# A change to a kernel

A Trainium2 kernel in Tile. Each change is traced through the code before it is run; then its result is given, and at the end why.

## The inputs

From the reference program:

~~~python
D_MODEL = 1024
BATCH = 1
SEQ = 1024
DEPTH = 2
DEC_BATCH = 8
DEC_SEQ = 8
PAST_LEN = 8192
PAGE_SIZE = 128
N_MIXERS = 2
N_HGRN = (DEPTH + 1) // 2
N_RWKV = DEPTH // 2
MIX_W = D_MODEL
HG_HEADS = 8
HG_DK = MIX_W // HG_HEADS
HG_DV = MIX_W // HG_HEADS
HG_CHUNK = 64
RW_N = 64
RW_HEADS = MIX_W // RW_N
RW_DECAY_LORA = 64
RW_ICL_LORA = 64
RW_VRES_LORA = 32
RW_LNX_EPS = 64e-5
MEM_LEN = 256
X_HEADS = 4
X_DH = 128
CROSS_W = X_HEADS * X_DH
BRANCH_W = MIX_W + CROSS_W
IN_COLS = 3 * MIX_W + CROSS_W + BRANCH_W
NORM_EPS = 1e-6
LOG_FLOOR = 1e-30
kernel_name = 'hgrn2_rwkv7_memxattn_decode_step'
F32 = jnp.float32
_first_inputs = setup_inputs
_narrow_inputs = setup_inputs
~~~

The reference program's inputs, by name, type and shape:

~~~text
x_prompt: float32 [1, 1024, 1024]
x_sample: float32 [8, 8, 1024]
mem_prompt: float32 [1, 256, 1024]
state_hgrn: float32 [1, 8, 8, 128, 128]
state_rwkv: float32 [1, 8, 16, 64, 64]
state_shift: float32 [1, 8, 1024]
cache_mem_k: float32 [2, 8, 256, 4, 128]
cache_mem_v: float32 [2, 8, 256, 4, 128]
norm_g: float32 [2, 1024]
w_in: float32 [2, 1024, 5120]
w_out: float32 [2, 1536, 1024]
mem_norm_g: float32 [2, 1024]
w_mem_kv: float32 [2, 1024, 1024]
hg_lb: float32 [1, 1024]
hg_onorm_g: float32 [1, 128]
rw_mu: float32 [1, 5, 1024]
rw_w0: float32 [1, 1024]
rw_w1: float32 [1, 1024, 64]
rw_w2: float32 [1, 64, 1024]
rw_a0: float32 [1, 1024]
rw_a1: float32 [1, 1024, 64]
rw_a2: float32 [1, 64, 1024]
rw_v0: float32 [0, 1024]
rw_v1: float32 [0, 1024, 32]
rw_v2: float32 [0, 32, 1024]
rw_kk: float32 [1, 1024]
rw_ka: float32 [1, 1024]
rw_rk: float32 [1, 16, 64]
rw_lnx_g: float32 [1, 1024]
rw_lnx_b: float32 [1, 1024]
final_g: float32 [1024]
~~~

## The kernel

This version passes the check below. Parts that the changes do not touch are left out, as marked.

~~~python
import math
from contextlib import ExitStack
import concourse.bass as bass
import concourse.tile as tile
from concourse import mybir
from concourse.masks import make_identity
from concourse._compat import with_exitstack
F32 = mybir.dt.float32
F32R = mybir.dt.float32r
I32 = mybir.dt.int32
AF = mybir.ActivationFunctionType
ALU = mybir.AluOpType
AX = mybir.AxisListType
PSUM = bass.MemoryType.PSUM
# ... lines 15 to 17 left out
NB = 8
LS = 8
TS = NB * LS
# ... lines 21 to 30 left out
GS = 8
XB = [2, 2]
OWB = 5
WHERE = dict(s="s", ec="a", ecs="a", S0="l", S1="l", yv="l", o4="l", Q0="q", Q1="q", BK0="b", BK1="b")
WHERE |= {t: "t" for t in ("Ld", "Lu", "L16", "pd", "XN", "XP", "XM")}
PARTS = dict(p="pre", c="score", t="tokens", i="inverse", m="merge")
PLAN, PLAN2 = [[(x[0], int(x[1:])) for x in l.split()] for l in (
    "x0 g0 x2 x1 g1 x3 s0 g2 g3 s1 g4 g7 p0 g5 c0 s2 s3", "t0 i0 m0 p1 g6 g8 g9 g10 g11")]
SIN = 0
EM = "sss"
ENG = dict(wm="gpsimd", um="gpsimd", vb="gpsimd", om="gpsimd", oa="gpsimd", bk0="gpsimd", bk1="vector", arA="gpsimd", arR="gpsimd", bx="vector", de="vector", ys="gpsimd", yr="vector", arC="gpsimd", sm="gpsimd", sa="vector", snm="vector", sna="vector", bkt="scalar", xm="scalar", ye="scalar")
WV = (3, 8)
WD = False
DLO = False
# ... lines 45 to 51 stand in the diff
HPS = dict(g=2, x=1, l=1, o=2, z=2)
LB = 1
OWA = 8
KS = [0, 1, 2, 3, 8, 9, 10, 11, 4, 5, 6, 7]
RB = 4
RW = 16
XH = 4
MEM = 256
INC = 5120
BW = 1536
EPS = 1e-6
CAP = 69.07755279
EXTOP = 60 * math.log(2.0)
QS = 128 ** -0.5
# ... lines 66 to 69 left out
def setup(ctx, tc, g):
# ... lines 71 to 84 left out
    g.ident = c.tile([128, 128], F32, name="ident")
    make_identity(nc, g.ident)
# ... lines 87 to 92 left out
    vp = es.enter_context(tc.tile_pool(name="vrp", bufs=1))
# ... lines 94 to 113 left out
    nc.tensor.transpose(pv[:, :128], vr, g.ident)
    g.vec = c.tile([128, 128], F32, name="vec")
    nc.vector.tensor_copy(g.vec, pv[:, :128])
    sh = vp.tile([64, 128], F32, name="sh")
    nc.sync.dma_start(out=sh, in_=g.state_shift[0].rearrange("b (k p) -> (b k) p", p=128))
    pv = g.psm.tile([128, 64], F32, name="psh", tag="m")
    nc.tensor.transpose(pv, sh, g.ident[:64, :64])
# ... lines 121 to 123 left out
    nc.vector.tensor_scalar(g.omu, g.vec[:, g.vo["mu"]:g.vo["mu"] + 48], -1.0, 1.0, op0=ALU.mult, op1=ALU.add)
# ... lines 125 to 127 left out
def pool(g, name, bufs, side="left"):
    return g.tc.tile_pool(name=name, bufs=bufs, side=side, reuse_waits="tile")
# ... lines 130 to 138 left out
def rstd_of(g, ss, n, scale, eps, p=128, sm=None):
# ... lines 140 to 142 left out
    nc.vector.tensor_scalar(v[:p, :n], ss, scale, eps, op0=ALU.mult, op1=ALU.add)
# ... lines 144 to 149 left out
    nc.vector.scalar_tensor_tensor(y[:p, :n], t[:p, :n], 1.5, y[:p, :n], op0=ALU.add, op1=ALU.mult)
# ... lines 151 to 157 left out
def split(g, hi, lo, src, ehi="act", elo="pool"):
    nc = g.nc
    if ehi == "act":
        nc.scalar.activation(hi, src, AF.Copy)
# ... lines 162 to 183 left out
        ps = g.psg.tile([128, 512], F32, name="pg", tag="g")
# ... lines 185 to 188 left out
def gemm_ko(g, w, xh, xl, evac):
# ... lines 190 to 192 left out
    ps = [g.psg.tile([128, 512], F32, name="pg", tag="g") for _ in PCS]
# ... lines 194 to 199 left out
def build_hT(g, xsrc, layer, hi, lo, sp):
    nc = g.nc
    gb = g.vec[:, g.vo["ng"] + layer * KT:g.vo["ng"] + (layer + 1) * KT]
    for i in range(NTT):
# ... lines 204 to 209 left out
        for b in range(2):
            ps = g.psm.tile([128, 4, 128], F32, name="pt", tag="m")
            for j in range(4):
                k = 4 * b + j
                nc.tensor.transpose(ps[:, j, :p], xs[:p, 128 * k:128 * k + 128], g.ident[:p, :p])
            nc.vector.tensor_tensor(h[:, 4 * b:4 * b + 4, :p], ps[:, :, :p],
                                    gb[:, 4 * b:4 * b + 4, None].to_broadcast([128, 4, p]), op=ALU.mult)
        sl = (slice(None), slice(None), slice(128 * i, 128 * i + p))
        split(g, hi[sl], lo[sl], h[:, :, :p], elo="dve")
def memory_kv(g, mp, sp, kT0, v0):
    nc = g.nc
    xs = [sp("mxs")[:, :D] for _ in range(2)]
# ... lines 222 to 226 left out
    for layer in range(2):
# ... lines 228 to 230 left out
        for i in range(2):
            h = sp("mx")[:, :D].rearrange("p (k t) -> p k t", t=128)
            for b in range(2):
                ps = g.psm.tile([128, 4, 128], F32, name="pt", tag="m")
                for j in range(4):
                    k = 4 * b + j
                    nc.tensor.transpose(ps[:, j, :], xs[i][:, 128 * k:128 * k + 128], g.ident)
                nc.vector.tensor_tensor(h[:, 4 * b:4 * b + 4], ps, gb[:, 4 * b:4 * b + 4, None].to_broadcast([128, 4, 128]),
# ... lines 239 to 241 left out
        ops.append((mh, ml))
    for layer in range(2):
# ... lines 244 to 250 left out
        for j in range(8):
            w = load_w(g, mp, g.w_mem_kv[layer, :, 128 * j:128 * j + 128], 128, elo="dve", raws=3)
            dst = kT[:, j, :] if j < 4 else vT[:, j - 4, :]
            gemm_cm(g, w, lambda k: mh[:, k], lambda k: ml[:, k], [(0, MEM)],
                    lambda ps, t0, n, dst=dst: nc.scalar.activation(dst, ps, AF.Copy))
# ... lines 256 to 266 left out
def softmax_rows(g, pool, ps, nblk, layer, rowmask=None):
    nc = g.nc
    P = pool.tile([128, 2, MEM], F32, name="prob", tag="prob", bufs=XB[layer])
# ... lines 270 to 284 left out
def cross_prompt(g, pool, q, h, kT, v, o, layer):
    nc = g.nc
    ps = g.psx.tile([128, 2, MEM], F32, name="pxs", tag="x")
    for b in range(2):
        nc.tensor.matmul(ps[:, b, :], q[:, 128 * b:128 * b + 128], kT[:, h, :], start=True, stop=True)
    P = softmax_rows(g, pool, ps, 2, layer)
# ... lines 291 to 300 left out
class Cross:
# ... lines 302 to 320 left out
    def sample(self, bs, sp):
        g, nc, pool, layer = self.g, self.g.nc, self.xc, self.layer
        grp, bb, n = bs[0] // 4, bs[0] % 4, len(bs)
        ts = slice(32 * grp, 32 * grp + 32)
        ps = g.psx.tile([128, n, MEM], F32, name="pss", tag="x")
# ... lines 326 to 339 left out
        P = softmax_rows(g, pool, ps, n, layer, g.bmask[:, bb:bb + n])
# ... lines 341 to 364 left out
def hgrn_masks(g, c, tmp):
    nc = g.nc
    si = tmp.tile([128, 32], I32, name="si")
    ti = tmp.tile([128, 32], I32, name="ti")
    xi = tmp.tile([128, 32], I32, name="xi")
    nc.gpsimd.iota(si, pattern=[[0, 32]], base=0, channel_multiplier=1)
    nc.gpsimd.iota(ti, pattern=[[1, 32]], base=0, channel_multiplier=0)
    nc.vector.tensor_scalar(si, si, 31, None, op0=ALU.bitwise_and)
    nc.vector.tensor_tensor(xi, si, ti, op=ALU.bitwise_xor)
# ... lines 374 to 376 left out
    nc.vector.tensor_tensor(u, ti, si, op=ALU.is_ge)
    nc.vector.tensor_scalar(a, xi, 2, None, op0=ALU.is_lt)
    base = c.tile([128, 32], F32, name="mbase")
# ... lines 380 to 387 left out
    nc.gpsimd.iota(ci, pattern=[[0, 4], [1, 64]], base=0, channel_multiplier=0)
    nc.gpsimd.iota(cb, pattern=[[1, 4], [0, 64]], base=0, channel_multiplier=0)
# ... lines 390 to 397 left out
        nc.gpsimd.iota(pi, pattern=[[0, 8]], base=0, channel_multiplier=1)
        nc.gpsimd.iota(bi, pattern=[[1, 8]], base=0, channel_multiplier=0)
# ... lines 400 to 504 left out
def hgrn_head(g, hd, wp, xh, xl, h2, hq, mbase, mlev, att, atts, oT):
# ... lines 506 to 535 left out
    S = hgrn_half(g, hd, 0, h2, own, mbase, mlev, qk[0], zn[0], lt[0], vv[0], att[0], None, oT[0], None)
    gemm_cm(g, w, xh, xl, HPCS[1:], ev_f)
    hgrn_half(g, hd, 1, h2, own, mbase, mlev, qk[1], zn[1], lt[1], vv[1], att[1], atts, oT[1], S)
def hgrn_half(g, hd, half, h2, own, mbase, mlev, qk, zn, lt, vv, att, atts, oT, S):
# ... lines 540 to 553 left out
        ps = g.ph["l"].tile([128, 5, 32], F32, name="plev", tag="m")
# ... lines 555 to 560 left out
    ps = diag_mms(kb, q, half)
# ... lines 562 to 565 left out
    dec, at = {1: f}, 0
# ... lines 567 to 570 left out
    two = lambda t: t.rearrange("p (b y) -> p b y", y=2)
# ... lines 572 to 584 left out
        ps = diag_mms(k, q, half and h < 8)
# ... lines 586 to 594 left out
    ps = g.ph["l"].tile([128, 4, 32], F32, name="plev", tag="m")
# ... lines 596 to 604 left out
    ps = g.ph["l"].tile([64, 4, 64], F32, name="plev", tag="m")
# ... lines 606 to 619 left out
    Ss = [S]
    for c in range(4):
        Sn = mt("S", 128)
        if Ss[-1] is None:
            nc.vector.tensor_copy(Sn, pd[:, c, :])
        else:
            nc.vector.scalar_tensor_tensor(Sn, Ss[-1], eb[:, c:c + 1], pd[:, c, :], op0=ALU.mult, op1=ALU.add)
        Ss.append(Sn)
    S = Ss[-1]
# ... lines 629 to 634 left out
    if not half:
        return S
    nc.gpsimd.dma_start(out=g.o_shp[0, 0, hd], in_=S)
    qm = mt("qm", 4, TS)
    nc.vector.tensor_tensor(qm, qe[:, None, 512:].to_broadcast([128, 4, TS]), g.cmask, op=ALU.mult)
    po = g.ph["z"].tile([64, 1, 128], F32, name="pos", tag="m")
    nc.tensor.matmul(po[:, 0, :], atts, vv[:64, 4], start=True, stop=False)
    S0, rs = [], [slice(32 * j, 32 * j + 32) for j in range(2)]
    for j in range(2):
        s0 = mt("S0", 4, 128)
        nc.sync.dma_start(out=s0, in_=g.state_hgrn[0, 4 * j:4 * j + 4, hd].rearrange("b d e -> d b e"))
        S0.append(s0)
    for b in range(4):
        for r, s0 in zip(rs, S0):
# ... lines 649 to 651 left out
    nc.tensor.transpose(pk, ke[:, 512:], g.ident)
    kt = mt("kts", 128, p=64)
    nc.scalar.activation(kt, pk, AF.Copy)
    vx = mt("vx", 4, 128, p=64)
    nc.vector.tensor_tensor(vx, vv[:64, 4:5].to_broadcast([64, 4, 128]),
                            g.bmask[:64, :4, None].to_broadcast([64, 4, 128]), op=ALU.mult)
    pds = [g.ph["z"].tile([128, 4, 128], F32, name="pds", tag="m") for _ in range(2)]
    for r, pd in zip(rs, pds):
        nc.tensor.matmul(pd, kt[r], vx[r], start=True, stop=True)
    for j, (s0, pd) in enumerate(zip(S0, pds)):
        nc.vector.tensor_tensor(s0, s0, ebs[:, 4 * j:4 * j + 4, None].to_broadcast([128, 4, 128]), op=ALU.mult)
        nc.vector.tensor_add(s0, s0, pd)
        nc.gpsimd.dma_start(out=g.o_shs[0, 4 * j:4 * j + 4, hd].rearrange("b d e -> d b e"), in_=s0)
def hgrn_norm_out(g, h2, po, n, p, dst):
# ... lines 666 to 669 left out
    nc.vector.tensor_reduce(ss[:p, :n], sq[:p, :n], axis=AX.X, op=ALU.add)
    r = rstd_of(g, ss[:p, :n], n, 1.0 / 128, EPS, p)
    on = h2.tile([128, 4, 128], F32, name="on", tag="on", bufs=1)
    nc.vector.tensor_tensor(on[:p, :n], po[:p, :n], r[:, :, None].to_broadcast([p, n, 128]), op=ALU.mult)
    pt = g.ph["o" if n > 1 else "z"].tile([128, n, p], F32, name="pot", tag="m")
    for c in range(n):
        nc.tensor.transpose(pt[:, c, :], on[:p, c, :], g.ident[:p, :p])
    nc.scalar.activation(dst, pt.rearrange("p a b -> p (a b)"), AF.Copy, scale=g.onorm)
class NextNorm:
    def __init__(self, g, hpp, tmp):
        nc = g.nc
        self.g, self.tmp = g, tmp
        self.Hp = hpp.tile([128, KT, TP + 1], F32, name="Hp")
        self.Hs = hpp.tile([128, KT, NB, LS + 1], F32, name="Hs")
        nc.vector.memset(self.Hp[:, :, 0:1], 0.0)
        nc.vector.tensor_copy(self.Hs[:, :, :, 0], g.shT.rearrange("p (b k) -> p k b", k=KT))
    def __call__(self, i, p, x, xs):
# ... lines 687 to 689 left out
        for b in range(2):
            ps = g.psm.tile([128, 4, 128], F32, name="pt", tag="m")
            for j in range(4):
                k = 4 * b + j
                nc.tensor.transpose(ps[:, j, :p], xs[:p, 128 * k:128 * k + 128], g.ident[:p, :p])
            gk = gb[:, 4 * b:4 * b + 4, None]
            if i < 8:
                nc.vector.tensor_tensor(Hp[:, 4 * b:4 * b + 4, 1 + 128 * i:129 + 128 * i], ps,
                                        gk.to_broadcast([128, 4, 128]), op=ALU.mult)
            else:
                for j in range(4):
                    nc.vector.tensor_scalar(Hs[:, 4 * b + j, :, 1:], ps[:, j, :64].rearrange("p (b s) -> p b s", s=LS),
                                            gb[:, 4 * b + j:4 * b + j + 1], None, op0=ALU.mult)
    def last_rows(self, tmp):
        g, nc, Hp, Hs = self.g, self.g.nc, self.Hp, self.Hs
        last, lr = tmp[:, :128], tmp[:, 128:]
        nc.vector.memset(last, 0.0)
        nc.vector.tensor_copy(last[:, 0:64].rearrange("p (b k) -> p b k", k=KT), Hs[:, :, :, LS].rearrange("p k b -> p b k"))
        nc.vector.tensor_copy(last[:, 64:72], Hp[:, :, TP])
        ps = g.psm.tile([128, 128], F32, name="pl", tag="m")
        nc.tensor.transpose(ps, last, g.ident)
# ... lines 711 to 743 left out
def out_proj(g, layer, ws, orp, orb, done, first=None, xp=None):
    nc, tc = g.nc, g.tc
    late = None
    for n, i in enumerate(SEQ):
# ... lines 748 to 761 left out
        ps = [g.psm.tile([128, 512], F32, name="pout", tag="m") for _ in range(2)]
# ... lines 763 to 779 left out
def rwkv_masks(g, rc, c):
    nc = g.nc
    BF16 = mybir.dt.bfloat16
    si = c.tile([128, 64], I32, name="rsi")
    ti = c.tile([128, 64], I32, name="rti")
    xi = c.tile([128, 64], I32, name="rxi")
    nc.gpsimd.iota(si, pattern=[[0, 64]], base=0, channel_multiplier=1)
    nc.gpsimd.iota(ti, pattern=[[1, 64]], base=0, channel_multiplier=0)
    nc.vector.tensor_scalar(si, si, 63, None, op0=ALU.bitwise_and)
    nc.vector.tensor_tensor(xi, si, ti, op=ALU.bitwise_xor)
    m = g.rmask = rc.tile([128, 2, 128], F32, name="rm")
    for e in range(2):
        nc.vector.tensor_tensor(m[:, e, 64 - 64 * e:128 - 64 * e], ti, si, op=ALU.is_gt)
        nc.vector.tensor_tensor(m[:, e, 64 * e:64 * e + 64], ti, si, op=ALU.is_ge)
    b = c.tile([128, 64], F32, name="rb")
    nc.vector.tensor_scalar(b, xi, LS, None, op0=ALU.is_lt)
    g.rmask_s = rc.tile([128, 128], F32, name="rms")
    nc.vector.tensor_tensor(g.rmask_s.rearrange("p (a t) -> p a t", a=2), m[:, 0].rearrange("p (a t) -> p a t", a=2),
                            b[:, None, :].to_broadcast([128, 2, 64]), op=ALU.mult)
    g.smask = rc.tile([128, 512], BF16, name="smask")
    nc.vector.memset(g.smask, 1.0)
    nc.vector.memset(g.smask[:, 0:512:64], 0.0)
    g.smask_s = rc.tile([128, 256], BF16, name="smask_s")
    nc.vector.memset(g.smask_s, 1.0)
    nc.vector.memset(g.smask_s[:, 0:256:LS], 0.0)
    g.BKz = [rc.tile([128, 2, 4, 4, 64], F32, name=f"BKz{k}") for k in range(2)]
    for k in range(2):
        for h in range(2):
            nc.gpsimd.memset(g.BKz[k][HV[1 - h], h], 0.0)
    g.Xc = rc.tile([128, 16, 16], F32, name="Xc")
    nc.vector.memset(g.Xc, 0.0)
    nc.vector.memset(g.Xc.rearrange("p r t -> p (r t)")[:, 0:256:17], 1.0)
    g.N1p = rc.tile([128, 16, 32], F32, name="N1p")
    for q in range(4):
        s = slice(32 * q, 32 * q + 32)
        nc.vector.tensor_copy(g.N1p[s], g.ident[s, None, s].to_broadcast([32, 16, 32]))
    g.m16 = rc.tile([128, 32], I32, name="m16")
    nc.gpsimd.iota(g.m16, pattern=[[0, 32]], base=0, channel_multiplier=1)
    nc.vector.tensor_scalar(g.m16, g.m16, 16, 4, op0=ALU.bitwise_and, op1=ALU.logical_shift_right)
    g.bm = rc.tile([128, 2], F32, name="bm")
# ... lines 820 to 825 stand in the diff
    nc.vector.memset(ob, 0.0)
    nc.vector.memset(ob[:64, 0:1], 1.0)
    nc.vector.memset(ob[64:, 1:2], 1.0)
    g.oblk = rc.tile([128, 128], F32R, name="oblk")
    nc.vector.tensor_copy(g.oblk.rearrange("p (h c) -> p h c", h=2), ob[:, :, None].to_broadcast([128, 2, 64]))
    g.c8 = rc.tile([128, 1], F32, name="c8")
    nc.vector.memset(g.c8, 8.0 * math.log(2.0))
    g.omka = rc.tile([128, KT], F32, name="omka")
    nc.vector.tensor_scalar(g.omka, g.vec[:, g.vo["ka"]:g.vo["ka"] + KT], -1.0, 1.0, op0=ALU.mult, op1=ALU.add)
    g.rkb = sp.tile([128, KT, 2], F32, name="rkb")
    nc.vector.tensor_tensor(g.rkb, ob[:, None, :].to_broadcast([128, KT, 2]),
                            g.vec[:, g.vo["rk"]:g.vo["rk"] + KT, None].to_broadcast([128, KT, 2]), op=ALU.mult)
def rwkv_layer(ctx, g, nn, left):
    nc, tc = g.nc, g.tc
# ... lines 840 to 851 left out
    sp = ctx.enter_context(pool(g, "spare", 1, "right"))
    g.bs = sp.tile([128, 9, 16], F32, name="bs")
    rp = es.enter_context(pool(g, "ring", 1, "right"))
    ev = es.enter_context(pool(g, "ev", EV, "right"))
    mxs = ExitStack()
    kc = mxs.enter_context(pool(g, "kc", 1, "right"))
    mx = mxs.enter_context(pool(g, "mx", 2, "right"))
# ... lines 859 to 873 left out
    def parts(k, t0, n):
        t1 = min(t0 + n, TP)
        yield slice(t0, t1), Hp[:, k, 1 + t0:1 + t1], Hp[:, k, t0:t1], lambda t: t
        if t0 + n == T:
            yield slice(TP, T), Hs[:, k, :, 1:], Hs[:, k, :, :LS], lambda t: t.rearrange("p (b s) -> p b s", s=LS)
    def own(x, t0, n, dve=False):
        for k in range(KT):
            for c, h, _, f in parts(k, t0, n):
                split(g, f(x[0](k)[:, c]), f(x[1](k)[:, c]), h, elo="dve" if dve or k % 2 else "pool")
    def blend(m, hs, ls, t0, n):
        for k in range(KT):
            x = mx.tile([128, T], F32, name="xm", tag="xm")
            for c, h, hq, f in parts(k, t0, n):
# ... lines 887 to 890 left out
                nc.vector.scalar_tensor_tensor(f(x[:, c]), hq, vcol(g, "mu", m * KT + k), f(x[:, c]), op0=ALU.mult, op1=ALU.add)
# ... lines 892 to 894 left out
    with pool(g, "lora", LB, "right") as lp:
# ... lines 896 to 905 left out
        for nm, v in (("l1a", omu), ("l1b", muv)):
            sc = wp.tile([128, KT, 2, 64], F32, name="l1s", tag="wraw", bufs=2)
            for z, m in enumerate((1, 4)):
                nc.vector.tensor_tensor(sc[:, :, z], raw[:, :, z], v[:, m * KT:m * KT + KT, None].to_broadcast([128, KT, 64]), op=ALU.mult)
            l1.append(hilo(nm, sc.rearrange("p k z c -> p (k z c)")))
        xh, xl = mix(None)
        ph, pl = ev.tile([128, T], F32R, name="ph", tag="s")[:, :1024].rearrange("p (a k t) -> a p k t", a=2, t=TS)
        for k in range(KT):
            f = lambda t: t[:, k].rearrange("p (b s) -> p b s", s=LS)
            split(g, f(ph), f(pl), Hs[:, k, :, :LS], elo="dve")
# ... lines 916 to 920 left out
        for t0, n in PCS:
# ... lines 922 to 924 left out
            ps, pq = (g.psg.tile([128, 512], F32, name="pg", tag="g") for _ in range(2))
# ... lines 926 to 940 left out
            nc.scalar.activation(nx[:, t0 + 1:t0 + m + 1], pq[:, :m], AF.Copy)
# ... lines 942 to 944 left out
            nc.scalar.activation(t1[HV[0], c], t1[HV[0], c], AF.Tanh)
# ... lines 946 to 961 left out
        outer(g.rw_w2[0], HV[0], HV[1], "w0", g.sgw)
        outer(g.rw_a2[0], HV[1], HV[0], "a0", g.agT)
    kps = ExitStack()
    kp = kps.enter_context(pool(g, "kp", 2, "right"))
    key_consts(g, kc, sp)
    tc.keep_in_program_order(nc.scalar.preload_act_table_set("natural_log_exp_and_others"))
    def proj(col0, cols, xh, xl, dst, fn, after=None, gemm=gemm_ko, raws=2, held=None):
        late = None
        for j in cols:
            w = load_w(g, wp, g.w_in[1, :, col0 + 128 * j:col0 + 128 * j + 128], 128, raws=raws)
            o = evslot()
            def evac(ps, t0, n):
# ... lines 974 to 977 left out
                else:
                    nc.scalar.activation(s, ps, AF.Copy)
# ... lines 980 to 982 left out
            if late:
                if held is not None and j == cols[-1]:
                    held.append(late)
# ... lines 986 to 988 left out
        if late:
            if held is not None:
                held.append(late)
# ... lines 992 to 998 left out
    for c in range(4):
        ws = [load_w(g, wp, g.w_in[1, 512 * q:512 * q + 512, 2048 + 256 * c:2048 + 256 * c + 256], 256, kt=4) for q in range(2)]
        ps = [g.psg.tile([128, 2, 256], F32, name="pg", tag="g") for _ in range(5)]
# ... lines 1002 to 1010 left out
        for j, z in enumerate(ps):
            p, n = (128, 2) if j < 4 else (64, 1)
            vt = mx.tile([128, 2, 256], F32, name="vt", tag="vt")
            nc.scalar.activation(vt[:p, :n], z[:p, :n], AF.Copy)
# ... lines 1015 to 1024 left out
    g.wp = wp = es.enter_context(pool(g, "wpg", 2, "right"))
# ... lines 1026 to 1029 left out
    g.psm, g.psg, g.psx = pool_ps("psscore", 2, side="right"), pool_ps("psg", 3), pool_ps("psx", 3, psx)
# ... lines 1031 to 1033 left out
    P = {"s": pS.enter_context(pool(g, "rs", 1)), "a": sp}
    with pool(g, "rtmp", 1) as tmp:
        rwkv_masks(g, P["s"], tmp)
    seq = [Blk(g, i, P, n) for n, i in enumerate(RSEQ)]
    prev = None
    for x in seq:
        if not x.sample:
            x.prev, prev = prev, x
    smp = next(x for x in seq if x.sample)
    ops = lambda n, *fs: [getattr(seq[n], f)() for f in fs] if n < len(seq) else None
    P["q"] = pS.enter_context(pool(g, "rq", 1))
    spare = [[rslot(t, i, F32) for i in (4, 5, 6)] for t in ("xhi", "xlo")]
    with pool(g, "xk", 1) as xk, pool(g, "xc", 1) as xc:
# ... lines 1047 to 1050 left out
        for kind, n in PLAN:
            if kind == "g":
                gate(n, gemm_cm if n else gemm_ko)
            elif kind == "x":
                cr.head(n)
            elif kind in PARTS:
                ops(n, PARTS[kind])
            else:
                cr.sample([2 * n, 2 * n + 1], fill)
    psx.close()
    g.psi, g.psn = pool_ps("psinv", 2), pool_ps("pssmp", 1)
    P["b"] = pS.enter_context(pool(g, "rb", 1))
    P["t"] = pS.enter_context(pool(g, "rt", 1))
# ... lines 1064 to 1069 left out
    with pool(g, "rl", 1, "right") as rl, pool(g, "sm2", 2, "right") as g.sm2:
        P["l"] = rl
        g.lg = rl.tile([128, 8, 128], F32, name="lgb")
        nc.gpsimd.dma_start(out=g.lg.rearrange("p c i -> p (c i)"), in_=g.rw_lnx_g.broadcast_to([128, D]))
        g.id2 = rl.tile([128, 64], F32, name="id2")
        nc.vector.tensor_add(g.id2, g.ident[:, :64], g.ident[:, 64:])
        g.ones2 = rl.tile([128, 128], F32, name="ones2")
        nc.vector.memset(g.ones2, 0.0)
        for h in range(2):
            nc.vector.memset(g.ones2[HV[h], HV[h]], 1.0)
        g.zb = rl.tile([128, 128], mybir.dt.bfloat16, name="zb")
        nc.vector.memset(g.zb, 0.0)
        g.chain = [g.psg.tile([128, 4, 128], F32, name=f"chain{j}", tag="g") for j in range(2)]
        g.chainS = g.psg.tile([128, 4, 128], F32, name="chainS", tag="g")
# ... lines 1084 to 1089 stand in the diff
        ops(0, "values")
        ops(2, "pre")
        pairs = list(range(8))
        for n, x in enumerate(seq):
            if n == SIN:
                smp.sample_in()
            x.chain()
            ops(n + 1, "values")
            weave(seq[n + 1].merge_steps() if n + 1 < len(seq) else (), seq[n + 2].score_steps() if n + 2 < len(seq) else (), *WV)
            ops(n + 2, "inverse")
            ops(n + 2, "tokens")
            if n > seq.index(smp) and pairs:
                smp.sample_out(pairs[:SOUT])
                pairs = pairs[SOUT:]
# ... lines 1104 to 1118 left out
        with pool(g, "owB", 1, "right") as owb, pool(g, "orp", 2, "right") as orp, pool(g, "orb2", 1, "right") as ore:
# ... lines 1120 to 1128 left out
def copy(nc, eng, dst, src):
    if eng == "scalar":
        nc.scalar.activation(dst, src, AF.Copy)
    else:
        getattr(nc, eng).tensor_copy(dst, src)
def weave(a, b, na, nb):
    its, n = [iter(a), iter(b)], (na, nb)
    while its[0] or its[1]:
        for x in range(2):
            for _ in range(n[x]):
                if its[x] and next(its[x], 0) == 0:
                    its[x] = None
def key_direction(g, kp, pr, k, slot_):
# ... lines 1142 to 1150 left out
    for t0, n in PCS:
        c = slice(t0, t0 + n)
        tl = lambda nm, dt=F32: kp.tile([128, 384], dt, name=nm, tag=nm)[:, :n]
        sh, sl, n2, rn = tl("sh", F32R), tl("sl", F32R), tl("n2"), tl("rn")
        sq = n2
        nc.scalar.activation(sq, k[:, c], AF.Square, scale=kkw)
        split(g, sh, sl, sq)
        ps = g.psm.tile([128, 512], F32, name="pn", tag="m")[:, :n]
        nc.tensor.matmul(ps, g.oblk, sh, start=True, stop=False)
        nc.tensor.matmul(ps, g.oblk, sl, start=False, stop=True)
# ... lines 1161 to 1165 left out
        nc.vector.scalar_tensor_tensor(rn, n2, 1.5, rn, op0=ALU.add, op1=ALU.mult)
# ... lines 1167 to 1170 left out
def bonus(g, pr, r, slot_):
# ... lines 1172 to 1179 left out
    for r in ((slice(0, 128),), HV)[pr // 4]:
        nc.vector.tensor_copy(g.bs[HV[r == HV[0]] if pr >= 4 else r, :8, 2 * pr:2 * pr + 2], pb[r, :8])
    nc.vector.tensor_copy(g.bs[:64, 8, 2 * pr:2 * pr + 2], pb[:64, 8])
class Blk:
    def __init__(self, g, i, pools, at):
        self.g, self.pools, self.at = g, pools, at
        self.sample = i == 8
        self.E, self.t0, self.n, self.i = (1 if i == 8 else 2), 128 * i, rows(i), i
        self.prev = None
    def tile(self, nm, tag, *shape, p=128):
        return self.pools[WHERE.get(tag, "1")].tile([p, *shape], F32, name=nm, tag=tag, bufs=RB1.get(tag, 1))
# ... lines 1191 to 1194 left out
    def pre(self):
        self.AR, self.ec = [], []
        for k in range(2):
            self.pre_group(k)
    def pre_group(self, k):
        g = self.g
        nc = g.nc
        def ld(src, nm):
            t = self.slot(nm)
            nc.sync.dma_start(out=t.rearrange("p (c t) -> p c t", c=4),
                              in_=src[512 * k:512 * k + 512, self.t0:self.t0 + self.n].rearrange("(c p) t -> p c t", p=128))
            return t
        sg = ld(g.sgw, "sg")
        kk = ld(g.kkT, "kk")
        bb = ld(g.bbT, "bb")
        k2 = ld(g.k2T, "k2")
# ... lines 1211 to 1217 stand in the diff
        En, E1 = sg, G
        nc.scalar.activation(En, G, AF.Exp, scale=KAP)
        nc.scalar.activation(E1, G, AF.Exp, scale=-KAP)
        v4 = lambda t: t.rearrange("p (c e t) -> p c e t", c=4, t=64)
        ai, ri = (slice(1, 2), slice(0, 1)) if self.sample else (slice(1, 3), slice(0, 4, 3))[::1 - 2 * k]
        for h in range(2):
            getattr(nc, ENG["bk0"]).tensor_mul(BK[HV[h], h, :, ri, :], v4(k2)[HV[h]], v4(En)[HV[h]])
        r = ld(g.rTr, "r")
        for h in range(2):
            getattr(nc, ENG["bk1"]).tensor_mul(BK[HV[h], h, :, ai, :], v4(bb)[HV[h]], v4(En)[HV[h]])
        c = LS if self.sample else 64
        cut = lambda t: t.rearrange("p (c x s) -> p c x s", c=4, s=c)
        A = AR[:, :, 1, :].rearrange("p c (x s) -> p c x s", s=c) if self.sample else AR[:, :, ai, :]
        getattr(nc, ENG["arA"]).tensor_mul(A[:, :, :, 1:], cut(kk)[:, :, :, 1:], cut(E1)[:, :, :, :c - 1])
        getattr(nc, ENG["arC"]).tensor_copy(A[:, :, :, 0:1], cut(kk)[:, :, :, 0:1])
        getattr(nc, ENG["arR"]).tensor_mul(AR[:, :, ri, :], v4(r), v4(E1))
        ec = self.tile("ec", "ecs" if self.sample else "ec", 4, 8 if self.sample else 2)
        nc.scalar.activation(ec, cut(E1)[:, :, :, c - 1], AF.Copy)
        self.ec.append(ec)
    def turn(self, e, k):
        return e if self.sample else e ^ k
    def acol(self, e, k):
        return HV[1 - self.turn(e, k)]
    def rcol(self, e, k):
        return HV[self.turn(e, k)]
    def score_steps(self):
        g, E = self.g, self.E
        nc = g.nc
        self.Q = []
        two = lambda t: t.rearrange("p a t -> p (a t)")
        for k in range(2):
            AR, BK = self.AR[k], g.BKz[k]
            Q = self.tile("Q", f"Q{(2 * self.at + k) % 6}", 2, 2, 4, 128)
            self.Q.append(Q)
            for e in range(E):
# ... lines 1253 to 1260 stand in the diff
    def score(self):
        for _ in self.score_steps():
            pass
    def tokens(self):
        g, E = self.g, self.E
        nc = g.nc
        two = lambda t: t.rearrange("p a t -> p (a t)")
        self.BKt = []
        for k in range(2):
            BK = g.BKz[k]
            if (self.i, k) == (7, 1):
                BKt = self.spare("BKt", "xhi4", 1024).rearrange("p (e c i) -> p e c i", e=2, c=4)
            else:
                BKt = self.tile("BKt", "BKts" if self.sample else f"BK{(2 * self.i + k) % 5}", E, 4, 128)
            self.BKt.append(BKt)
            for h in range(2):
                ps = g.psm.tile([128, E, 4, 64], F32, name="pbk", tag="m")
                for e in range(E):
                    for j in range(4):
                        nc.tensor.transpose(ps[:, e, j], two(BK[HV[h], h, j, 2 * e:2 * e + 2]), g.ident[HV[h], HV[h]])
                copy(nc, ENG["bkt"], BKt[:, :, :, HV[h]], ps)
    def values(self):
        g = self.g
        nc = g.nc
        self.UV = []
        for k in range(2):
            UV = self.tile("UV", "UVs" if self.sample else "UV", self.E, 4, 128)
            for e in range(self.E):
                r = self.turn(e, k)
                getattr(nc, ENG["um"]).memset(UV[HV[1 - r], e], 0.0)
                t0 = self.t0 + 64 * e
                nc.sync.dma_start(out=UV[HV[r], e].rearrange("p c i -> p (c i)"), in_=g.vtk[t0:t0 + 64, 512 * k:512 * k + 512])
            self.UV.append(UV)
    def inverse(self):
        g, E, Q = self.g, self.E, self.Q
        nc = g.nc
        quart = [(e, q, slice(64 * (1 - e) + 32 * q, 64 * (1 - e) + 32 * q + 32)) for e in range(E) for q in range(2)]
        al = slice(64, 128) if self.sample else slice(0, 128)
        na = 64 if self.sample else 128
        un = lambda k, e, s, c: Q[k][s, self.turn(e, k), :, :, c].rearrange("p h c t -> p (h c) t")
# ... lines 1301 to 1303 left out
        for k in range(2):
            for e, q, s in quart:
                for b in range(2):
                    o = 16 * b + 8 * k
                    nc.scalar.activation(Ld[s, :, o:o + 8].rearrange("p t u -> p u t"), un(k, e, s, ac(e, 32 * q + 16 * b, 16)),
                                         AF.Copy, scale=g.bm[s, b:b + 1])
# ... lines 1310 to 1315 left out
        for t in range(1, 16):
            nc.vector.tensor_tensor(pd[al, :t, :t], Xc[al, :t, :t], L16[al, t:t + 1, :t].to_broadcast([na, t, t]), op=ALU.mult)
            nc.vector.tensor_reduce(Xc[al, :t, t], pd[al, :t, :t], axis=AX.X, op=ALU.add)
        XI = self.tile("XI", "Ld", 16, 2, 16)
        for b in range(2):
            nc.scalar.activation(XI[al, :, b], Xc[al], AF.Copy, scale=g.bm[al, b:b + 1])
        XN = self.tile("XN", "XN", 16, 32)
        XP = self.tile("XP", "XP", 16, 32)
        nc.vector.transpose(XN[al].rearrange("p u (b r) -> p r b u", b=2), XI[al].rearrange("p r b t -> p r (b t)"))
        nc.vector.transpose(XP[al].rearrange("p u (b t) -> p t b u", b=2), XI[al].rearrange("p r b t -> p t b r"))
        self.XN, self.XP = XN, XP
    def merge_steps(self):
        g, Q, XN, XP = self.g, self.Q, self.XN, self.XP
# ... lines 1329 to 1332 left out
        tl = lambda nm: g.psi.tile([128, 16, 32], F32, name=nm, tag="i")
# ... lines 1334 to 1341 left out
        def to_q(z, e, s, c):
            for k in range(2):
                nc.scalar.activation(un(k, e, s, c), z[:, 8 * k:8 * k + 8], AF.Copy)
        Qu = lambda u, e, s, o: Q[u // 8][s, self.turn(e, u // 8), u % 8 // 4, u % 4, ac(e, o, 32)]
        same = lambda e, q, s: s
# ... lines 1347 to 1349 left out
        prods("pn1", order, same, lambda u, e, q, s: Qu(u, e, s, 32 * q), lambda u, e, q, s: XN[s, u],
              lambda z, e, q, s: nc.vector.copy_predicated(N1[s], g.m16[s, None, :].to_broadcast([32, 16, 32]), z))
        yield
        prods("px32", lo, same, lambda u, e, q, s: XP[s, u], lambda u, e, q, s: N1[s, u],
              lambda z, e, q, s: copy(nc, ENG["xm"], XM[s], z))
        yield
        prods("py32", order, same, lambda u, e, q, s: N1[s, u], lambda u, e, q, s: XP[s, u],
# ... lines 1357 to 1363 left out
    def merge(self):
        for _ in self.merge_steps():
            pass
    def sample_state(self, p):
        g = self.g
        nc = g.nc
        S0T = self.tile("S0T", "S0T", NB, 64)
        ps = g.psn.tile([128, NB, 64], F32, name="ps0", tag="n")
        for b0 in range(0, NB, 4):
            Sn0 = self.tile("Sn0", "Sn0", 4, 2, 64, p=64)
            for h in range(2):
                nc.sync.dma_start(out=Sn0[:, :, h, :], in_=g.state_rwkv[0, b0:b0 + 4, 2 * p + h].rearrange("b i j -> i b j"))
            for bb in range(4):
                nc.tensor.transpose(ps[:, b0 + bb, :], Sn0[:, bb].rearrange("p h j -> p (h j)"), g.ident[:64, :64])
        nc.scalar.activation(S0T, ps, AF.Copy)
        return S0T
# ... lines 1380 to 1395 stand in the diff
        AR, Q, BKt, UV = self.AR, self.Q, self.BKt, self.UV
        yv = self.yv = [self.tile("yv", "yv", 4, 128) for _ in range(2)]
        S = self.prev.S if self.prev else None
        for e in range(E):
            wh, yh = [self.acol(e, k) for k in range(2)], [self.rcol(e, k) for k in range(2)]
            Gs = g.chain
            jh = [(j, h) for j in range(4) for h in range(2)]
            each = [(k, j, h) for j, h in jh for k in range(2)]
            seq1 = [(k, j, h) for k in range(2) for j, h in jh]
            eb, ec_, ey = [each if x == "i" else seq1 for x in EM]
            def start(k):
# ... lines 1407 to 1418 stand in the diff
                                                   UV[k][:, e, j, HV[h]], start=False, stop=(j, h) == (3, 1))
            def evW(k):
                W = self.tile("W", "W", 4, 128)
                getattr(nc, ENG["wm"]).memset(W[yh[k]], 0.0)
                if WD and k:
                    nc.vector.tensor_copy(W[wh[k]], Gs[k][wh[k]])
                else:
                    nc.scalar.activation(W[wh[k]], Gs[k][wh[k]], AF.Copy)
                Ws.append(W)
            Ws = []
            if EM[0] == "i":
                start(0)
                start(1)
# ... lines 1432 to 1441 left out
            def cmm(k, j, h):
                nc.tensor.matmul(Gs[k][wh[k], j, HV[h]], Q[k][:, e, h, j, self.acol(e, k)], Ws[k][:, j, HV[h]],
                                 start=True, stop=True)
            def evU(k):
                if WD and not k:
                    nc.scalar.activation(UV[k][wh[k], e], Gs[k][wh[k]], AF.Copy)
                else:
                    nc.vector.tensor_copy(UV[k][wh[k], e], Gs[k][wh[k]])
# ... lines 1450 to 1456 left out
            ymm = lambda k, j, h: nc.tensor.matmul(Gs[k][yh[k], j, HV[h]], Q[k][:, e, h, j, self.rcol(e, k)],
                                                   UV[k][:, e, j, HV[h]], start=False, stop=(j, h) == (3, 1))
            yev = lambda k: copy(nc, ENG["ye"], yv[k][yh[k]], Gs[k][yh[k]])
            Sn = []
            for k in range(2):
                pS = g.chainS
                if not self.sample:
                    for j in range(4):
                        for h in range(2):
                            nc.tensor.matmul(pS[HV[h], j, HV[h]], BKt[k][:, e, j, HV[h]], UV[k][:, e, j, HV[h]],
                                             start=True, stop=True)
                    Sk = self.tile("S", f"S{k}", 4, 128)
                    ecb = self.ec[k][:, :, e:e + 1].to_broadcast([128, 4, 128])
                    if S:
                        nc.vector.tensor_add(Sk, pS, S[k])
# ... lines 1472 to 1474 left out
                    Sn.append(Sk)
# ... lines 1476 to 1484 left out
            S = Sn or S
        self.S = None if self.sample else S
    def final_state(self):
        g = self.g
        nc = g.nc
        for k in range(2):
            pf = g.psm.tile([128, 4, 128], F32, name="pf", tag="m")
            for j in range(4):
                nc.tensor.transpose(pf[:, j], self.S[k][:, j], g.ident)
            sfo = self.tile("sfo", "o4", 4, 64)
            for h in range(2):
                nc.vector.tensor_copy(sfo[HV[h]], pf[HV[h], :, HV[h]])
            for h in range(2):
                nc.gpsimd.dma_start(out=g.o_srp[0, 0, 8 * k + h:8 * k + 8:2].rearrange("c i j -> i c j"), in_=sfo[HV[h]])
    def sample_out(self, pairs):
        g = self.g
        nc = g.nc
        for p in pairs:
            k, j = p // 4, p % 4
            st = lambda t: t[0, :, 2 * p:2 * p + 2].rearrange("b h i j -> (h i) b j")
            Sn = self.tile("Sn", "Sn0", NB, 64)
            nc.sync.dma_start(out=Sn, in_=st(g.state_rwkv))
            ps = g.psn.tile([128, NB, 64], F32, name="psn", tag="n")
            bx = self.tile("bx", "AS0", 2, NB, 64)
            for h in range(2):
                getattr(nc, ENG["bx"]).tensor_mul(bx[:, h], self.BKt[k][:, 0, j:j + 1, HV[h]].to_broadcast([128, NB, 64]),
                                     g.blk[:, :, None].to_broadcast([128, NB, 64]))
                nc.tensor.matmul(ps[HV[h]], self.UV[k][:, 0, j, HV[h]], bx[:, h], start=True, stop=True)
            nc.vector.tensor_add(Sn, ps, Sn)
            de = self.tile("de", "SnT", NB, 64)
            getattr(nc, ENG["de"]).tensor_mul(de, g.id2[:, None, :].to_broadcast([128, NB, 64]),
                                 self.ec[k][:, j, :, None].to_broadcast([128, NB, 64]))
            ps = g.psn.tile([128, NB, 64], F32, name="pec", tag="n")
# ... lines 1518 to 1523 left out
    def out_group(self, k, last):
        g, yv, n = self.g, self.yv[k], self.n
        nc = g.nc
        mul, add = [getattr(nc, "vector" if last else ENG[x]) for x in ("om", "oa")]
        heads = lambda t: t.rearrange("p c (h i) -> p (c h) i", h=2)
        free = {"vv": "xlo4 xlo5", "sqt": "xhi5 xhi6", "oT": "xlo6 xhi4"}
        o4 = lambda nm: (self.spare(nm, free[nm].split()[k], 512).rearrange("p (c i) -> p c i", c=4) if last
                         else self.tile(nm, "o4", 4, 128))
        vv = o4("vv")
# ... lines 1533 to 1538 left out
        (nc.vector if last else getattr(nc, ENG["vb"])).tensor_mul(v, v, g.bs[:n, self.i, 8 * k:8 * k + 8, None].to_broadcast([n, 8, 64]))
        y = heads(yv[:n])
        mu = g.sm2.tile([128, 8], F32, name="gmu", tag="gmu")[:n]
        nc.vector.tensor_reduce(mu, y, axis=AX.X, op=ALU.add)
        nc.vector.tensor_scalar(mu, mu, 1.0 / 64, None, op0=ALU.mult)
        (nc.vector if last else getattr(nc, ENG["ys"])).tensor_tensor(y, y, mu[:, :, None].to_broadcast([n, 8, 64]), op=ALU.subtract)
        sqt = heads(o4("sqt")[:n])
        nc.scalar.activation(sqt, y, AF.Square)
        vs = g.sm2.tile([128, 8], F32, name="gvs", tag="gvs")[:n]
        nc.vector.tensor_reduce(vs, sqt, axis=AX.X, op=ALU.add)
        rs = rstd_of(g, vs, 8, 1.0 / 64, 64e-5, n, g.sm2)
        (nc.vector if last else getattr(nc, ENG["yr"])).tensor_tensor(y, y, rs[:, :, None].to_broadcast([n, 8, 64]), op=ALU.mult)
        mul.tensor_mul(yv[:n], yv[:n], g.lg[:n, 4 * k:4 * k + 4])
        add.tensor_add(yv[:n], yv[:n], vv[:n])
        oT = o4("oT")
        pt = g.psn.tile([128, 4, 128], F32, name="pyt", tag="n")
        for j in range(4):
            nc.tensor.transpose(pt[:, j, :n], yv[:n, j], g.ident[:n, :n])
# ... lines 1557 to 1562 left out
HV = (slice(0, 64), slice(64, 128))
# ... lines 1564 to 1572 left out
def tile_trunk(ctx: ExitStack, tc: tile.TileContext, *aps):
    g = K()
    for n, a in zip(INS + [n for n, _ in OUTS], aps):
# ... lines 1576 to 1579 left out
def kernel(**inputs):
# ... lines 1581 to 1587 left out
    for name in INS:
        a = _np.ascontiguousarray(inputs[name])
        arrays[f"in_{name}_dram"] = a
        args.append(nc.dram_tensor(f"in_{name}_dram", a.shape, _mybir.dt.from_np(a.dtype), kind="ExternalInput").ap())
    for i, (_, shape) in enumerate(OUTS):
        args.append(nc.dram_tensor(f"out_{i}_dram", shape, F32, kind="ExternalOutput").ap())
# ... lines 1594 to 1597 left out
~~~

## The check

Each version is built for the chip and then run in the instruction-level simulator with its race detector on. The run must end, and the outputs must be finite and agree with the reference within bounds. A version can fail by a data race, a semaphore race, a deadlock, NaN or inf, wrong values, a read of memory that it has not written, or a refusal by the build. The simulator fills memory that was never written with NaN and refuses most reads of bytes that still belong to an earlier tile. Tile gives a tile its slot at its first write; tiles of one tag take their slots in the order in which the code first writes them, while other ready work may be reordered; a deadlock over slots is found when the kernel is built. The race detector takes semaphore waits and drains, with what follows from them, as order. Queue order serves between TensorE's matmuls and transposes, except in the row-tile case below; on another engine it does not order a compute instruction's write after an earlier compute instruction's read, whatever the distance. It also counts as data races, when nothing orders them, two engines on one PSUM bank and 32-partition quadrant, reads included; two matmuls from different row tiles of one tiling mode into one bank and quadrant; and two Pool instructions in which different Q7 cores both read or both write the same 16 partitions, the cores being counted from each operand's start partition. A wait on an engine's compute instruction covers its earlier compute instructions. Most reads of SBUF or PSUM bytes last written under another tensor's name are refused, padding included.

## Change 1, to the kernel above

~~~diff
--- before.py
+++ after.py
@@ -45,7 +45,7 @@
 OWP = "rrrwrrwr"
 ODVE = True
 GQ = ()
-RB1 = dict(s=5, AR=6, Q=6, BKt=5, BKts=2, UV=3, UVs=2, XN=1, XP=1, W=3, S0=2, S1=2, yv=3, o4=3, ec=6, ecs=2, Sn0=2)
+RB1 = dict(AS0=2, s=5, AR=6, Q=6, BKt=5, BKts=2, UV=2, UVs=2, XN=1, XP=1, W=3, S0=2, S1=2, yv=3, o4=3, ec=6, ecs=2, Sn0=2)
 BF = dict(hs=3, oT=3, qk=3, zn=3, lt=4, kb=2, tot=2, vv=3, cmp=2, kt=1, S=6, qm=1, kts=1, S0=2, vx=1)
 QW = 640
 EV = 5
@@ -820,6 +820,22 @@
     nc.vector.tensor_copy(g.bm[:, 1:2], g.m16[:, 0:1])
     nc.vector.tensor_scalar(g.bm[:, 0:1], g.bm[:, 1:2], -1.0, 1.0, op0=ALU.mult, op1=ALU.add)
     nc.vector.memset(g.m16[:, 16:], 0)
+def sample_perm(g, rc, c):
+    nc = g.nc
+    q, u, col = (c.tile([128, 1], I32, name=f"pm{n}") for n in range(3))
+    nc.gpsimd.iota(q, pattern=[[0, 1]], base=0, channel_multiplier=1)
+    nc.vector.tensor_scalar(u, q, 1, None, op0=ALU.logical_shift_right)
+    nc.vector.tensor_tensor(u, u, q, op=ALU.bitwise_xor)
+    nc.vector.tensor_scalar(col, u, 16, 6, op0=ALU.bitwise_and, op1=ALU.logical_shift_left)
+    for m, sh, op in ((1, 6, ALU.logical_shift_left), (96, 2, ALU.logical_shift_right), (14, 1, ALU.logical_shift_right)):
+        nc.vector.tensor_scalar(u, q, m, sh, op0=ALU.bitwise_and, op1=op)
+        nc.vector.tensor_tensor(col, col, u, op=ALU.add)
+    ti = c.tile([128, 128], I32, name="pmt")
+    nc.gpsimd.iota(ti, pattern=[[1, 128]], base=0, channel_multiplier=0)
+    g.perm = rc.tile([128, 2, 128], F32, name="perm")
+    for x in range(2):
+        nc.vector.tensor_tensor(g.perm[:, x], ti, col.to_broadcast([128, 128]), op=ALU.is_equal)
+        nc.vector.tensor_scalar(col, col, 32, None, op0=ALU.add)
 def key_consts(g, rc, sp):
     nc = g.nc
     ob = rc.tile([128, 2], F32, name="ob")
@@ -1084,6 +1100,8 @@
         nc.vector.memset(g.chainS, 0.0)
         p1 = ExitStack()
         P["1"] = p1.enter_context(pool(g, "r1", 1, "right"))
+        with pool(g, "ptmp", 1, "right") as tmp:
+            sample_perm(g, P["1"], tmp)
         ops(1, "tokens")
         ops(1, "score")
         ops(1, "inverse")
@@ -1211,7 +1229,10 @@
         a = self.at % 3
         AR = self.spare("AR", f"{('xhi', 'xlo')[k]}{4 + a}", 1024)
         AR = AR.rearrange("p (c e t) -> p c e t", c=4, t=64)
-        self.AR.append(AR)
+        cols = AR[:, :, :2].rearrange("p c e t -> p c (e t)")
+        self.AR.append(cols if self.sample else AR)
+        if self.sample:
+            AR = cols.rearrange("p c (t a) -> p c a t", a=2)
         BK = g.BKz[k]
         G = self.slot("G")
         nc.vector.tensor_tensor_scan(G, g.smask_s if self.sample else g.smask, sg, 0.0, op0=ALU.mult, op1=ALU.add)
@@ -1253,8 +1274,11 @@
                 for h in range(2):
                     ps = g.psm.tile([128, 4, 128], F32, name="psc", tag="m")
                     for j in range(4):
-                        nc.tensor.matmul(ps[:, j], two(BK[:, h, j, 2 * e:2 * e + 2]), two(AR[:, j, 2 * e:2 * e + 2]),
-                                         start=True, stop=True)
+                        if self.sample:
+                            out, cols = ps[:, j].rearrange("p (a t) -> p a t", a=2), AR[:, j].rearrange("p (t a) -> p a t", a=2)
+                        else:
+                            out, cols = ps[:, j], two(AR[:, j, 2 * e:2 * e + 2])
+                        nc.tensor.matmul(out, two(BK[:, h, j, 2 * e:2 * e + 2]), cols, start=True, stop=True)
                     m = g.rmask_s if self.sample else g.rmask[:, self.turn(e, k)]
                     nc.vector.tensor_tensor(Q[:, e, h], ps, m[:, None].to_broadcast([128, 4, 128]), op=ALU.mult)
                     yield
@@ -1380,16 +1404,17 @@
     def sample_in(self):
         g = self.g
         nc = g.nc
-        self.AS0 = self.tile("AS0", "AS0", 4, 2, 128)
+        self.AS0 = [self.tile("AS0", "AS0", 2, 4, 128) for _ in range(2)]
         for p in range(8):
             S0T = self.sample_state(p)
-            o = HV[p // 4]
-            for h in range(2):
-                ps = g.psn.tile([128, 2, NB, LS], F32, name="pas", tag="n")
-                for bb in range(NB):
-                    nc.tensor.matmul(ps[o, :, bb, :], S0T[HV[h], bb, :], self.AR[p // 4][HV[h], p % 4, :2, LS * bb:LS * bb + LS],
+            k, j = p // 4, p % 4
+            ps = g.psn.tile([128, 2, 2, 64], F32, name="pas", tag="n")
+            for b in range(NB):
+                for h in range(2):
+                    nc.tensor.matmul(ps[32 * (b % 4):32 * (b % 4) + 32, b // 4, h, :],
+                                     self.AR[k][HV[h], j, 32 * (b // 2):32 * (b // 2) + 32], S0T[HV[h], b, :],
                                      start=True, stop=True)
-                nc.scalar.activation(self.AS0[o, p % 4, h], ps[o].rearrange("p a b t -> p (a b t)"), AF.Copy)
+            nc.scalar.activation(self.AS0[k][:, :, j, :], ps.rearrange("p q h v -> p q (h v)"), AF.Copy)
     def chain(self):
         g, E = self.g, self.E
         nc = g.nc
@@ -1407,12 +1432,10 @@
                 G = Gs[k]
                 if not self.sample and not S:
                     nc.tensor.matmul(G, g.zb, g.zb[:, None, :].to_broadcast([128, 4, 128]), start=True, stop=False)
+                for q in range(2 if self.sample else 0):
+                    nc.tensor.matmul(G, g.perm[:, q], self.AS0[k][:, q], start=q == 0, stop=False)
                 for j in range(4):
-                    if self.sample:
-                        for h in range(2):
-                            nc.tensor.matmul(G[:, j, HV[h]], self.AS0[HV[k], j, h], g.ident[HV[k], HV[k]],
-                                             start=j + h == 0, stop=False)
-                    elif S:
+                    if S:
                         nc.tensor.matmul(G[:, j], AR[k][:, j, 2 * e:2 * e + 2].rearrange("p a t -> p (a t)"), S[k][:, j],
                                          start=j == 0, stop=False)
             bmm = lambda k, j, h: nc.tensor.matmul(Gs[k][wh[k], j, HV[h]], Q[k][:, e, h, j, self.acol(e, k)],
~~~

### Trace

1. Hunks in order.
- `RB1`: `AS0=2` added, `UV` 3 to 2; pool tags AS0 (pool "1") and UV (pool "1").
- New `sample_perm`: I32 temporaries `pm0..2`, `pmt`; builds `g.perm` [128,2,128] F32 on Pool and VectorE.
- Call of `sample_perm` with the new pool `ptmp`; `perm` lives in `P["1"]`.
- `pre_group`: for the sample block, `self.AR` holds `cols` [128,4,128], written through the interleaved view `(t a)`.
- `score_steps`: sample matmul with 3-D `out` and strided `cols` into `psc` (tag "m").
- `sample_in`: two AS0 tiles [128,2,4,128]; one `pas` tile [128,2,2,64] per pair (pool `psn`, tag "n"); operands swapped; loop b outer, h inner.
- `start(k)`: two `perm` matmuls into `g.chain[k]` replace the eight identity matmuls.

2. `sample_in`, shapes and legality. `ps` holds 2·2·64 = 256 fp32 = 1024 bytes per partition, within one 2 KiB bank. Stationary `self.AR[k][HV[h], j, 32*(b//2):...]` is [64,32]; moving `S0T[HV[h], b, :]` is [64,64]; output is 32 partitions by 64 columns. Both operands start on the same partition, 0 or 64, and the output starts at 0, 32, 64 or 96. The Trainium skill, "TensorE: Matmul & The Clock Gate", takes the row tile from the operands' start partition and the column tile from the output's, at those multiples of 32. The positions are legal.

3. The loop by hand for p=0 (k=0, j=0).
- b=0, h=0: operand rows 0-63, out partitions 0-31, columns 0-63.
- b=0, h=1: operand rows 64-127, out partitions 0-31, columns 64-127.
- b=1, h=0 and 1: out partitions 32-63, same columns, AR columns 0-31.
- b=4: out partitions 0-31, columns 128-191 and 192-255, AR columns 64-95.
- b=7, h=1: rows 64-127, out partitions 96-127, columns 192-255, AR columns 96-127.
All 128 partitions and 256 columns are written before the `activation` reads `ps`, so that read finds no unwritten bytes. Each matmul has `start=True, stop=True`; nothing accumulates, so cleared bits leave earlier data as it stands.

4. Question: do two row tiles write one bank and quadrant? The pair (b=0,h=0), (b=0,h=1) are consecutive TensorE instructions, of the same 64×32 tiling, from row tiles 0 and 64, into quadrant 0 of the single `pas` bank. The removed code had `ps = g.psn.tile(...)` inside `for h in range(2)`. With `pool_ps("pssmp", 1)` the h=1 tile had to wait for the release of the h=0 tile, that is for the `activation` that emptied it, which had itself waited on the h=0 matmuls. That chain of waits leaves with the block. In the new code both halves write one tile, at disjoint columns, with no other engine between them. Tile gives two TensorE instructions queue order only, which does not serve across row tiles. Could an input wait order them? The h=1 matmul reads `S0T`, written once by `nc.scalar.activation(S0T, ps, AF.Copy)` before both, and `AR`, written in `pre`. Neither wait follows from completion of the h=0 matmul. The Trainium skill, "PSUM — Partial Sum Buffer", states that different row tiles cannot access one bank at once, and that such writes into one bank and quadrant raise the collision error. The suspicion holds: a bank conflict, 8 pairs at least per p, present on every schedule.

5. `sample_perm`, values. With q = 32·(b%4) + 16·(b%2 of the token's batch) + 2·t + a for a row of AS0: `u = (q>>1) ^ q`; `& 16` keeps bit 4 of q xor bit 5 of q. The row is valid when the token's batch parity (bit 4) equals b's parity (bit 5); otherwise `16 << 6` = 1024 pushes `col` beyond 127 and the row of `perm` is zero. The other terms: `(q&1)<<6` = 64a, `(q&96)>>2` = 8·(b%4), `(q&14)>>1` = t. Then `+32` for x=1 (b = 4..7). Test: q=51 (b%4=1, parity 1, t=1, a=1) gives 64+8+1 = 73, token 9 in half a=1. q=19 has bit 4 set, bit 5 clear: 1024 added, dropped. The map returns `(a, token)`, the layout of the old `"p a b t -> p (a b t)"`. Sums stay far below 2^24.

6. `sample_perm`, legality and order. Each `tensor_scalar` pairs bitwise ops on I32, the form of `g.m16` in `rwkv_masks`. `q`, `ti` are written by Pool `iota` and read by VectorE under Tile's semaphores; the two `iota` write different tiles, each from partition 0, so each core keeps its own 16 partitions. `col += 32` after the `is_equal` read is a write after read on VectorE, a dependency that Tile records. All inputs start at partition 0. The name `g.perm` is written in full before `chain`.

7. `pre_group` for the sample. The view `"p c (t a) -> p c a t"` has shape [128,4,2,64]. `A = AR[:, :, 1, :]` writes odd columns, `AR[:, :, ri, :]` with `ri = slice(0, 1)` even columns; together all 128 of `cols`. Splitting a stride-2 axis into `(x s)` with s=8 is expressible. In `score_steps`, `"p (t a) -> p a t"` restores a-major order, and `out` is the same contiguous 128 columns as before. Q is unchanged by this hunk.

8. `start(k)`. `g.perm[:, q]` is [128,128], `self.AS0[k][:, q]` is [128,4,128] = 512 columns, `G` is one full bank. `start=q == 0` clears and writes the whole bank, q=1 accumulates. Discarded rows meet zeros of `perm` and are finite products. The following `if S:` is skipped for the sample provided `prev` is None, as `self.prev = None` and the `if not x.sample` loop give. These use full 128 rows, so no row-tile clash.

9. Slots. AS0: two tiles of 4096 bytes, both alive until the sample's `chain`; `AS0=2` covers them. `bx` (tag AS0, 2·8·64·4 = 4096 bytes) comes only for `n > seq.index(smp)`, after their release. UV=2: `values` of block n+1 is issued after `x.chain()`, and each of its tiles of tag UV takes a slot freed by chain n or an earlier one, which needs nothing from block n+1's UV. `out_group` lines that might read UV are left out and are not judged. Space: UV loses 4096 bytes, AS0 gains 4096, `perm` adds 1024 and `ptmp` about 600 for a moment; the total cannot be formed from the printed lines.

10. Weighing. The values, shapes and slot counts traced above hold. The one fault is step 4: row tiles 0 and 64 writing one quadrant of the `pas` bank back to back, at the first `sample_in` pair, independent of schedule. A refusal at build for space or for the new access patterns remains possible but no printed line shows it. The forecast is a data race reported as a PSUM bank conflict in `sample_in`.

Verdict before the run: it fails with a data race (chance of passing: 7 in 100).

### Result

The version failed with a data race.

~~~text
PsumBankConflict: PSUM bank conflict (core 0): PE WRITE(pas_18315) and the earlier PE WRITE(pas_18315) both use PSUM bank 5, partitions 0-31, and nothing orders them: the earlier instruction is PE instruction #10963 and engine PE is only synchronized with PE instructions through #10955. PSUM collision: two Tensor Engine matmuls from different row tiles (stationary operands at SBUF partitions 0 and 64, tiling mode 64x32) write the same PSUM bank quadrant (partitions 0-31 and 0-31) without ordering. The PE array runs different row tiles of one tiling mode concurrently; on trn2 this is NRT error 1004 (PSUM_COLLISION) at 4 or more fp32 columns per matmul and silently wrong sums at 1-2 columns.
Prior Instruction I-18316 :  PE Matmult wait:S[Activation_49]>=1495 out=[dt.float32@pas_18315_set:[[256, 32], [1, 64]]] in=[dt.float32@S0T_18298_set:[[512, 64], [1, 64]], dt.float32@AR_17555_set:[[1088, 64], [1, 32]]] start_tensor_calc=True stop_tensor_calc=True tile_size=(64, 32) tile_position=(0, 0) 
Current Instruction I-18317 :  PE Matmult out=[dt.float32@pas_18315_set+64:[[256, 32], [1, 64]]] in=[dt.float32@S0T_18298_set+32768:[[512, 64], [1, 64]], dt.float32@AR_17555_set+69632:[[1088, 64], [1, 32]]] start_tensor_calc=True stop_tensor_calc=True tile_size=(64, 32) tile_position=(64, 0) 
~~~

## Trying a fix

Step 4 found this: I-18316 and I-18317 are b=0's h=0 and h=1 matmuls, row tiles 0 and 64 of tiling 64x32, in `pas`, bank 5, partitions 0-31. A repair needs a wait between h halves; a tile per h on `psn`'s single slot gives it.

~~~diff
--- before.py
+++ after.py
@@ -1409,11 +1409,11 @@
             S0T = self.sample_state(p)
             k, j = p // 4, p % 4
-            ps = g.psn.tile([128, 2, 2, 64], F32, name="pas", tag="n")
-            for b in range(NB):
-                for h in range(2):
-                    nc.tensor.matmul(ps[32 * (b % 4):32 * (b % 4) + 32, b // 4, h, :],
+            for h in range(2):
+                ps = g.psn.tile([128, 2, 64], F32, name="pas", tag="n")
+                for b in range(NB):
+                    nc.tensor.matmul(ps[32 * (b % 4):32 * (b % 4) + 32, b // 4, :],
                                      self.AR[k][HV[h], j, 32 * (b // 2):32 * (b // 2) + 32], S0T[HV[h], b, :],
                                      start=True, stop=True)
-            nc.scalar.activation(self.AS0[k][:, :, j, :], ps.rearrange("p q h v -> p q (h v)"), AF.Copy)
+                nc.scalar.activation(self.AS0[k][:, :, j, HV[h]], ps, AF.Copy)
     def chain(self):
         g, E = self.g, self.E
~~~

Each `pas` tile now receives one row tile only. The h=1 tile waits for the ScalarE copy of h=0, which waits for its matmuls. Eight matmuls still fill all 128 partitions and 128 columns, and the two copies fill 128 columns of each AS0 row. The tile shrinks, so space does not grow. The remaining risk is a fault later in the run, such as the strided score operands or the `perm` accumulation, which the early stop may have hidden. Chance of passing: 83 in 100.

The patched version passed the check.

The run confirms that the slot wait ends the conflict, in the simulator only, as the patched version was not run on a chip. The patch cures the fault. It gives up the single copy per pair and the overlap of the `h` halves. "A repair needs a wait between h halves" is false: tiles in two banks would serve. The two copies fill 256 columns of each AS0 row, not "128 columns".

## Why change 1 failed

The rule is in the message and in the Trainium skill, "PSUM — Partial Sum Buffer": different row tiles of one tiling mode may not write one bank and quadrant at once, even at disjoint columns. Before the change, allocating `pas` inside `for h in range(2)` from the one-slot `pssmp` pool protected these lines. A chip would be harmed (not run): at 64 fp32 columns per matmul, the message gives NRT error 1004.

The trace in hindsight. Step 4 decided it, with the pair and the lost slot wait. One sentence is false: step 6 says that each `tensor_scalar` in `sample_perm` pairs bitwise ops, but the first does one shift alone and the last is a single `ALU.add` of 32; nothing turned on it. Step 10's doubt about the build is settled: it accepted the space and the new access patterns. The patched version leaves `sample_perm`, the interleaved `cols`, `start(k)` and `UV=2` unchanged and passes, which agrees with steps 5 to 9 in the simulator, though no run tested those hunks alone. Step 9 left `out_group`'s possible UV reads unjudged because those lines are left out. No second fault showed.

To carry over. When a change makes one PSUM tile take matmuls that read operands from different start partitions (here `HV[h]`, 0 and 64), as by hoisting the tile out of a loop, check whether matmuls of different row tiles of one tiling mode now write one bank and quadrant. Disjoint columns and queue order do not separate them; separate live tiles or a wait do.
